# A change to a kernel

A Trainium2 kernel in raw Bass. Each change is traced through the code before it is run; then its result is given, and at the end why.

## The inputs

From the reference program:

~~~python
D_MODEL = 1024
BATCH = 1
SEQ = 512
DEPTH = 1
DEC_BATCH = 8
DEC_SEQ = 16
PAST_LEN = 128
CHUNK = 64
Q_BLOCK = 128
N_MIXERS = 2
SB_HEADS = 16
SB_HEAD_DIM = D_MODEL // SB_HEADS
RW_HEAD_DIM = 64
RW_HEADS = D_MODEL // RW_HEAD_DIM
DECAY_LORA = 64
AAA_LORA = 64
GATE_LORA = 160
N_EXPERTS = 16
N_GROUPS = 4
EXPERTS_PER_GROUP = N_EXPERTS // N_GROUPS
TOP_K = 2
D_EXPERT = 512
NORM_EPS = 1e-6
LNX_EPS = 64e-5
kernel_name = 'hybrid_stickbreak_rwkv7_grouped_moe_stream_step'
_drawn_inputs = setup_inputs
def setup_inputs(seed: int = 0) -> dict:
    key = jax.random.key(seed)
    ks = iter(jax.random.split(key, 48))
    f32 = jnp.float32
    nrm = lambda shape, scale: jax.random.normal(next(ks), shape, f32) * scale
    D = D_MODEL
    return {
        'x_prompt': nrm((BATCH, SEQ, D), 1.0),
        'x_sample': nrm((DEC_BATCH, DEC_SEQ, D), 1.0),
        'cache_sb_k': nrm((DEC_BATCH, PAST_LEN, SB_HEADS, SB_HEAD_DIM), 1.0),
        'cache_sb_v': nrm((DEC_BATCH, PAST_LEN, SB_HEADS, SB_HEAD_DIM), 1.0),
        'state_rw_wkv': nrm((DEC_BATCH, RW_HEADS, RW_HEAD_DIM, RW_HEAD_DIM), 0.5),
        'state_rw_shift': nrm((DEC_BATCH, 1, D), 1.0),
        'c_prompt': nrm((BATCH, D), 1.0),
        'c_sample': nrm((DEC_BATCH, D), 1.0),
        'ada_w': nrm((DEPTH, D, 6 * D), 0.5 * D ** -0.5),
        'ada_b': nrm((DEPTH, 6 * D), 0.02),
        'norm_mix_g': 1.0 + nrm((DEPTH, D), 0.02),
        'norm_ffn_g': 1.0 + nrm((DEPTH, D), 0.02),
        'final_norm_g': 1.0 + nrm((D,), 0.02),
        'sb_w_qkv': nrm((D, 3 * D), D ** -0.5),
        'sb_w_o': nrm((D, D), D ** -0.5),
        'rw_mu': jax.random.uniform(next(ks), (6, D), f32, 0.0, 1.0),
        'rw_w_r': nrm((D, D), D ** -0.5),
        'rw_w_k': nrm((D, D), D ** -0.5),
        'rw_w_v': nrm((D, D), D ** -0.5),
        'rw_w0': jax.random.uniform(next(ks), (D,), f32, -5.0, 0.0),
        'rw_w1': nrm((D, DECAY_LORA), D ** -0.5),
        'rw_w2': nrm((DECAY_LORA, D), 0.5 * DECAY_LORA ** -0.5),
        'rw_a0': nrm((D,), 0.3),
        'rw_a1': nrm((D, AAA_LORA), D ** -0.5),
        'rw_a2': nrm((AAA_LORA, D), 0.5 * AAA_LORA ** -0.5),
        'rw_g1': nrm((D, GATE_LORA), D ** -0.5),
        'rw_g2': nrm((GATE_LORA, D), GATE_LORA ** -0.5),
        'rw_k_k': 0.85 + nrm((D,), 0.02),
        'rw_k_a': 1.0 + nrm((D,), 0.02),
        'rw_r_k': nrm((RW_HEADS, RW_HEAD_DIM), 0.1),
        'rw_lnx_g': 1.0 + nrm((D,), 0.02),
        'rw_lnx_b': nrm((D,), 0.02),
        'rw_w_o': nrm((D, D), D ** -0.5),
        'router_w': nrm((D, N_EXPERTS), D ** -0.5),
        'router_bias': nrm((N_EXPERTS,), 0.01),
        'exp_w_gate': nrm((DEPTH, N_EXPERTS, D, D_EXPERT), D ** -0.5),
        'exp_w_up': nrm((DEPTH, N_EXPERTS, D, D_EXPERT), D ** -0.5),
        'exp_w_down': nrm((DEPTH, N_EXPERTS, D_EXPERT, D), D_EXPERT ** -0.5),
    }
def setup_inputs(seed=0):
    import zlib
    import numpy as np
    out = dict(_drawn_inputs(seed))
    spreads = {}
    factors = {'norm_mix_g': 3.01, 'final_norm_g': 2.883}
    for name, (base, spread) in spreads.items():
        noise = np.random.default_rng([zlib.crc32(name.encode()), seed]).standard_normal(out[name].shape)
        drawn = base * np.exp(spread * noise) if base else spread * noise
        out[name] = __import__('jax').numpy.asarray(drawn.astype(out[name].dtype))
    for name, factor in factors.items():
        out[name] = (out[name] * factor).astype(out[name].dtype)
    return out
~~~

## The kernel

This version passes the check below. Parts that the changes do not touch are left out, as marked.

~~~python
from contextlib import ExitStack
import concourse.bass as bass
from concourse import mybir
F32 = mybir.dt.float32
I32 = mybir.dt.int32
BF16 = mybir.dt.bfloat16
F32R = mybir.dt.float32r
ALU = mybir.AluOpType
ACT = mybir.ActivationFunctionType
AX_X = mybir.AxisListType.X
P = 128
D = 1024
KD = D // P
SEQ = 512
NS = 8
SS = 16
NSAM = NS * SS
PAST = 128
TOK = SEQ + NSAM
NT = TOK // P
NTP = SEQ // P
NC = 1 + NS
H = 16
HD = 64
NPAIR = H // 2
CW = 32
NG4 = P // CW
ADW = 512
BIAS_ROW = CW - 1
NE = 16
NGRP = 4
EPG = NE // NGRP
FE = 512
KF = FE // P
EPS = 1e-6
SCALE = HD ** -0.5
def stream_step(nc, io):
    with ExitStack() as ctx:
        build(nc, io, ctx)
def build(nc, io, ctx):
    def sb(name, shape, dt=F32, c=ctx):
        return c.enter_context(nc.sbuf_tensor(name, shape, dt))
    def next_place():
        return -(-nc.sbuf_base // 32) * 32
    def sem(name):
        return ctx.enter_context(nc.semaphore(name))
    x_tok = sb("x_tok", [P, NT, D])
    h_T_at = next_place()
    h_T = sb("h_T", [P, KD, TOK])
    ident = sb("ident", [P, P])
# ... lines 51 to 59 left out
    zero_a = sb("zero_a", [P, 1])
    phase_a = ExitStack()
    o_T_at = next_place()
    o_T = sb("o_T", [P, NPAIR, TOK], c=phase_a)
    mod_rows = sb("mod_rows", [P, 8, ADW], c=phase_a)
    ada_w_at = next_place()
    ada_w = sb("ada_w", [P, 3, KD, ADW], c=phase_a)
    w_pair_at = next_place()
    w_pair = sb("w_pair", [P, 3, KD, P], c=phase_a)
    wp_lo = nc.alloc_sbuf_tensor_at("wp_lo", [P, 3, KD, P], F32R, offset=w_pair_at, align_bytes=32)
    wp_hi = nc.alloc_sbuf_tensor_at("wp_hi", [P, 3, KD, P], F32R, offset=ada_w_at + 4 * KD * ADW, align_bytes=32)
    o_lo = nc.alloc_sbuf_tensor_at("o_lo", [P, NPAIR, TOK], F32R, offset=o_T_at, align_bytes=32)
    o_hi = nc.alloc_sbuf_tensor_at("o_hi", [P, NPAIR, TOK], F32R, offset=w_pair_at, align_bytes=32)
    wo_lo = nc.alloc_sbuf_tensor_at("wo_lo", [P, NPAIR, D], F32R, offset=ada_w_at + 4 * KD * ADW, align_bytes=32)
    wo_hi = nc.alloc_sbuf_tensor_at("wo_hi", [P, NPAIR, D // 2], F32R, offset=ada_w_at, align_bytes=32)
    h_lo = nc.alloc_sbuf_tensor_at("h_lo", [P, KD, TOK], F32R, offset=h_T_at, align_bytes=32)
    h_hi = nc.alloc_sbuf_tensor_at("h_hi", [P, KD, TOK], F32R, offset=ada_w_at + 4 * KD * (ADW + 3 * P), align_bytes=32)
    past_k = sb("past_k", [P, NS, P], c=phase_a)
    past_v = sb("past_v", [P, NS, P], c=phase_a)
    past_kT = sb("past_kT", [P, NS, P], c=phase_a)
    q_z = sb("q_z", [P, 2, TOK], c=phase_a)
    k_T = sb("k_T", [P, TOK], c=phase_a)
    v_T_at = next_place()
    v_T = sb("v_T", [P, SEQ], c=phase_a)
    qkv_s = sb("qkv_s", [P, 3, P], c=phase_a)
    k_tok = sb("k_tok", [P, NT, P], c=phase_a)
    v_tok = sb("v_tok", [P, NT, P], c=phase_a)
    ntri_at = next_place()
    ntri = sb("ntri", [P, P], c=phase_a)
    ntri_r = nc.alloc_sbuf_tensor_at("ntri_r", [P, P], F32R, offset=ntri_at, align_bytes=32)
    nones = sb("nones", [P, P], c=phase_a)
    zeros = sb("zeros", [P, D // 2], c=phase_a)
    c_T = sb("c_T", [P, KD, CW], c=phase_a)
    ZC = 6 * 512
    ZH = ZC // 2
    ew_at = next_place()
    ew_t = sb("ew_t", [P, ZC], c=phase_a)
    ew_sp = sb("ew_sp", [P, ZC], c=phase_a)
    ew_w = sb("ew_w", [P, ZC], c=phase_a)
    sp_hi = nc.alloc_sbuf_tensor_at("sp_hi", [P, ZC], F32R, offset=ew_at, align_bytes=32)
    sp_lo = nc.alloc_sbuf_tensor_at("sp_lo", [P, ZC], F32R, offset=ew_at + 8 * ZC, align_bytes=32)
    sp_sums = nc.alloc_sbuf_tensor_at("sp_sums", [P, 6 * P], F32, offset=v_T_at, align_bytes=32)
    ada_w3 = nc.alloc_sbuf_tensor_at("ada_w3", [P, KD, ADW], F32, offset=ew_at + 4 * (ZC + 2 * D), align_bytes=32)
    c_rows = mod_rows[:, 6:8, :].rearrange("p a n -> p (a n)")
    c_tmp = mod_rows[:, 4:6, :].rearrange("p a n -> p (a n)")
    in_rows = v_T[0:64, 0:P]
    xs = [ew_t[:, 0:1024], ew_t[:, 1024:2048], ew_t[:, 2048:3072], ew_sp[:, 0:1024], ew_sp[:, 1024:2048]]
    x_sq = o_T[:, :, :].rearrange("p k n -> p (k n)")[:, 0:D]
    w_o = ada_w[:, 1:3, :, :].rearrange("p a k n -> p (a k n)").rearrange("p (k n) -> p k n", n=D)
    phase_a.close()
    MAX_SLOTS = NE + 2 * TOK // P - 1
    exp_w = sb("exp_w", [P, 2, 3 * 4096])
    gate2 = sb("gate2", [P, 2, D])
    std2 = sb("std2", [P, NT])
    ones_b = sb("ones_b", [P, P], BF16)
    before_b = sb("before_b", [P, P], BF16)
    chosen_b = sb("chosen_b", [P, NT, NE], BF16)
    router_w = sb("router_w", [P, KD, CW])
    expert_sel = sb("expert_sel", [P, NE])
    logits_T = sb("logits_T", [P, P])
# ... lines 120 to 142 left out
    TAB_E, TAB_N = 0, MAX_SLOTS + 1
    TAB_F = TAB_N + 1
    TAB_G = TAB_F + MAX_SLOTS + 1
    TAB_W = TAB_G + MAX_SLOTS + 1
    TAB_L = TAB_W + MAX_SLOTS + 1
    TAB = TAB_L + 1
# ... lines 149 to 166 left out
    RING = 4
    UK = KD // RING
    w_lo = sb("w_lo", [P, RING, UK * FE], F32R)
    gate_diag = sb("gate_diag", [P, NT, 2, P])
    w_hi = nc.alloc_sbuf_tensor_at("w_hi", [P, RING, UK * FE], F32R, offset=h_T_at, align_bytes=32)
    y_rows = exp_w[:, 0, 0:NT * 2 * D].rearrange("p (t r n) -> p t r n", r=2, n=D)
    g_fin = exp_w[:, 1, 4096:4096 + D]
    g_ffn = tmp
    ZIN = -(-(MAX_SLOTS + 1) // (NPAIR - 1))
    ZOUT = -(-(MAX_SLOTS - NE - 1) // (NPAIR - 1))
    slots_in = nc.dram_tensor("slots_in", [ZIN * (NPAIR - 1) * P, D], F32, kind="Internal").ap()
    slots_out = nc.dram_tensor("slots_out", [(NE + 1 + ZOUT * (NPAIR - 1)) * P, D], F32, kind="Internal").ap()
    slots_in_z = slots_in.rearrange("(p n) (a c) -> p (n a) c", p=P, a=2)
    slots_out_z = slots_out[NE * P:, :].rearrange("(p n) (a c) -> p (n a) c", p=P, a=2)
    def zero_rows(n):
        return zeros[:, :].unsqueeze(1).to_broadcast([P, 2 * n, D // 2])
    z = ctx.enter_context(nc.psum_tensor("z", [P, ZC], F32))
    fill_ps = ctx.enter_context(nc.psum_tensor("fill_ps", [P, 2, 512], F32))
    def zb(b, a=0, e=512):
        return z[:, 512 * b + a:512 * b + e]
    def blocks_of(buf, first, step, n):
        lo = first - first % step
        return buf[:, lo:lo + step * n].rearrange("p (n c) -> p n c", c=step)[:, :, first % step:first % step + P]
# ... lines 190 to 226 left out
    wp_hi_ready = sem("wp_hi_ready")
    wp_lo_ready = sem("wp_lo_ready")
    modT_ready = sem("modT_ready")
    mod_T_mm = sem("mod_T_mm")
    ada_mm = sem("ada_mm")
    ada_kept = sem("ada_kept")
    z_ready = sem("z_ready")
    fill_ready = sem("fill_ready")
    fill_kept = sem("fill_kept")
    abs_ready = sem("abs_ready")
    exp_ready = sem("exp_ready")
    ln_ready = sem("ln_ready")
    sp_ready = sem("sp_ready")
    sp_masked = sem("sp_masked")
    keep_sum = sem("keep_sum")
    sp_hi_ready = sem("sp_hi_ready")
    sp_lo_ready = sem("sp_lo_ready")
    sums_ready = sem("sums_ready")
    tri_ready = sem("tri_ready")
    logw_ready = sem("logw_ready")
    w_ready = sem("w_ready")
    w_masked = sem("w_masked")
    o_ready = sem("o_ready")
    o_kept = sem("o_kept")
    rows_loaded = sem("rows_loaded")
    exp_loaded = [sem(f"{c}_loaded") for c in ("gate", "up", "down")]
    x_slot_loaded = sem("x_slot_loaded")
    y_slot_stored = sem("y_slot_stored")
    zeros_stored = sem("zeros_stored")
    consts_b = sem("consts_b")
    scattered = sem("scattered")
    gathered = [sem(f"gathered{t}") for t in range(NT)]
    bias_loaded = sem("bias_loaded")
    rows_mm = sem("rows_mm")
    rows_kept = sem("rows_kept")
    o_hi_ready = sem("o_hi_ready")
    o_lo_ready = sem("o_lo_ready")
# ... lines 264 to 302 left out
    def phase_b_sync(sp):
# ... lines 304 to 328 left out
        with sp.Fori(0, n) as j:
# ... lines 330 to 332 left out
            def fetch_over(i):
                sp.wait_ge(exp_loaded[i], 16 * (j + 2))
                sp.nop(nofuse=True)
                load_expert(sp, i, fetch, fetch % 2, then != after)
            sp.wait_ge(lo_ready, (2 * RING) * j + RING)
# ... lines 338 to 347 left out
        for i in range(3):
            sp.wait_ge(exp_loaded[i], 16 * (n + 2))
        sp.nop(nofuse=True)
        sp.dma_start(g_fin, io["final_norm_g"].unsqueeze(0).to_broadcast([P, D])).then_inc(rows_loaded, 16)
        for t in range(NT):
            sp.wait_ge(y_ready, t + 1)
            dst = yp_v[:, t, :] if t < NTP else ys_v
            sp.dma_start(dst, y_rows[:, t, 0, :]).then_inc(y_stored, 16)
        sp.wait_ge(y_stored, 16 * NT)
    def load_expert(sp, i, e, b, cond):
        more = {} if cond is None else {"cond": cond}
        dst = exp_w[:, bass.ds(b, 1), i * 4096:(i + 1) * 4096].rearrange("p b (k f) -> p b k f", f=(FE, FE, D)[i])
        src = io[("exp_w_gate", "exp_w_up", "exp_w_down")[i]][0].rearrange("e (k p) f -> p e k f", p=P)
        sp.dma_start(dst, src[:, bass.ds(e, 1)], **more).then_inc(exp_loaded[i], 16)
    def raw_unit(b, u):
        return exp_w[:, bass.ds(b, 1), u * UK * FE:(u + 1) * UK * FE]
    def hi_unit(act, b, u):
        act.activation(w_hi[:, u % RING, :].unsqueeze(1), raw_unit(b, u), ACT.Copy).then_inc(hi_ready, 1)
    def lo_unit(dve, b, u):
        dve.tensor_tensor(w_lo[:, u % RING, :].unsqueeze(1), raw_unit(b, u), w_hi[:, u % RING, :].bitcast(F32).unsqueeze(1),
                          ALU.subtract).then_inc(lo_ready, 1)
    def slot_expert(eng, j):
        return eng.value_load(slot_tab[0:1, bass.ds(j, 1)], min_val=0, max_val=NE - 1)
    def slot_fetched(eng, j):
        return eng.value_load(slot_tab[0:1, bass.ds(j + TAB_W, 1)], min_val=16, max_val=16 * (MAX_SLOTS + 2))
    def phase_b_pool(pool):
# ... lines 374 to 397 left out
        for r, slots in ((0, before_last), (1, n)):
            pool.wait_ge(y_slot_stored, slots * 16 + 16)
            pool.nop(nofuse=True)
            for t in range(NT):
                pool.indirect_dma_start(out=y_rows[:, t, r, :], out_offset=None, in_=slots_out[:, :],
                                        in_offset=bass.IndirectOffsetOnAxis(ap=row_i[:, t, r:r + 1], axis=0)
                                        ).then_inc(gathered[t] if r else first_gathered, 16)
    def rms(act, src, dst, done, count):
        act.activation(sq_tmp[:, :], src, ACT.Square, accum_out=dst).then_inc(sq_ready, 1)
        act.wait_ge(sq_ready, count)
        act.activation(dst, dst, ACT.Sqrt, scale=1.0 / D, bias=eps1[:, 0:1]).then_inc(done, 1)
    def phase_b_act(act):
        for k in range(NPAIR):
            if k < NPAIR - 1:
                act.wait_ge(wo_used, k + 1)
            else:
                act.wait_ge(proj_ready, NT)
            act.activation(wo_hi[:, k, :], w_o[:, k, D // 2:D], ACT.Copy).then_inc(wo_hi_ready, 1)
        for t in range(NT + 3):
            if t < NT:
                act.wait_ge(proj_added, NT + t + 1)
                rms(act, x_tok[:, t, :], std2[:, t:t + 1], std2_ready, NT + t + 1)
            if t >= 3:
                u = t - 3
                act.wait_ge(route_mm, u + 1)
                if u:
                    act.wait_ge(logits_ready, u)
                act.activation(logits_T[:, :], fill_ps[:, 1, 0:P], ACT.Copy).then_inc(route_kept, 1)
        act.activation(zero_a[:, :], eps1[:, :], ACT.Exp).then_inc(table_set, 1)
        act.wait_ge(logits_ready, NT)
# ... lines 428 to 436 left out
        act.wait_ge(table_set, 2)
        act.activation(zero_a[:, :], eps1[:, :], ACT.Copy).then_inc(y_slot_kept, 1)
        act.wait_ge(y_slot_kept, 1)
        with act.Fori(0, n) as j:
# ... lines 441 to 447 left out
            act.wait_ge(unit_used, (2 * RING) * j + RING)
            act.activation(sig[:, :], zb(0), ACT.Sigmoid).then_inc(gate_sig, 1)
            b = slot_expert(act, j + 1) % 2
            act.wait_ge(exp_loaded[0], slot_fetched(act, j + 1))
# ... lines 452 to 455 left out
            act.wait_ge(y_slot_stored, 16 * (j + 1))
            act.activation(y_slot[:, :], z[:, 1024:2048], ACT.Copy).then_inc(y_slot_kept, 1)
        for t in range(NT):
            if t:
# ... lines 460 to 463 left out
    def rest_of_wo(dve, c, k):
        cols = slice(c * D // 2, (c + 1) * D // 2)
        dve.wait_ge(wo_hi_ready, c * NPAIR + k + 1)
        dve.tensor_tensor(wo_lo[:, k, cols], w_o[:, k, cols], wo_hi[:, k, :].bitcast(F32),
                          ALU.subtract).then_inc(wo_lo_ready, 1)
    def keep_rows(dve, rs):
        for r in rs:
            kind, part = r // 2, r % 2
            dve.wait_ge(rows_mm, r + 1)
            if kind == 2:
                dve.wait_ge(rows_loaded, 48)
                dve.scalar_tensor_tensor(out=scale2[:, part, :], in0=pair_ps(r), scalar=1.0, in1=g_ffn[:, :],
                                         op0=ALU.add, op1=ALU.mult).then_inc(rows_kept, 1)
            else:
                dst = {0: gate1, 1: shift2, 3: gate2}[kind]
                dve.tensor_copy(dst[:, part, :], pair_ps(r)).then_inc(rows_kept, 1)
    def add_projected(dve, q):
        c, t = divmod(q, NT)
        cols = slice(c * D // 2, (c + 1) * D // 2)
        dve.wait_ge(proj_ready, q + 1)
        if q == 0:
            dve.wait_ge(rows_kept, 6)
        else:
            dve.wait_ge(proj_added, q)
        dve.tensor_tensor(tmp[:, cols], zb(q % 4), gate1[:, t // NTP, cols], ALU.mult).then_inc(proj_kept, 1)
        dve.wait_ge(proj_kept, q + 1)
        dve.tensor_tensor(x_tok[:, t, cols], x_tok[:, t, cols], tmp[:, cols], ALU.add).then_inc(proj_added, 1)
    def phase_b_dve(dve):
        n_step = [0]
        def step(ins):
            n_step[0] += 1
            ins.then_inc(route_step, 1)
            dve.wait_ge(route_step, n_step[0])
# ... lines 497 to 526 left out
        def ranks(v, n, out):
            for j in range(EPG):
                for lo, hi, op in ((0, j, ALU.is_gt), (j + 1, EPG, ALU.is_ge)):
                    if hi > lo:
                        ins = dve.tensor_tensor(cmp4[:, 0:n, lo:hi, j], v[:, :, j:j + 1].to_broadcast([P, n, hi - lo]),
                                                v[:, :, lo:hi], op)
            step(ins)
            step(dve.tensor_reduce(out, cmp4[:, 0:n], AX_X, ALU.add))
# ... lines 535 to 585 left out
        for r, src in ((0, sel), (1, rows)):
# ... lines 587 to 591 left out
        def keep_slotT(j):
            dve.wait_ge(x_slotT_mm, j + 1)
            rows_T = z[:, 2048:3072].rearrange("p (k c) -> p k c", c=P)
            dve.tensor_copy(x_slotT_hi[:, :, :], rows_T).then_inc(x_hi_ready, 1)
            dve.wait_ge(x_hi_ready, j + 1)
            dve.tensor_tensor(x_slotT_lo[:, :, :], rows_T, x_slotT_hi[:, :, :].bitcast(F32),
                              ALU.subtract).then_inc(x_slotT_kept, 1)
        for t in range(NT):
            for r in range(2):
# ... lines 601 to 608 left out
        with dve.Fori(0, n) as j:
# ... lines 610 to 613 left out
            dve.wait_ge(gate_sig, j + 1)
            dve.tensor_tensor(sig[:, :], sig[:, :], zb(0), ALU.mult).then_inc(sig_step, 1)
            dve.wait_ge(sig_step, j + 1)
            dve.wait_ge(unit_used, (2 * RING) * (j + 1))
            for a in range(2):
                cols = slice(a * FE // 2, (a + 1) * FE // 2)
                dve.tensor_tensor(hid[:, cols], sig[:, cols], zb(1)[:, cols], ALU.mult).then_inc(hid_ready, 1)
            for a in range(2):
                dve.wait_ge(hidT_mm, 2 * j + a + 1)
# ... lines 623 to 643 left out
    def pair_ps(r):
        b = 2 * (r % 3) if r < 6 else 2 * (7 - r)
        return z[:, 512 * b:512 * b + 1024]
    def mix_ps(t):
        return z[:, 1024 * (t % 3):1024 * (t % 3) + 1024]
    def phase_b_pe(pe):
        def acc(out, lhsT, rhs, start=False, stop=False):
            return pe.matmul(out, lhsT, rhs, start=start, stop=stop, skip_group_check=True)
        def spread(r):
            kind, part = r // 2, r % 2
            for c in range(2):
                mm = acc(pair_ps(r)[:, 512 * c:512 * c + 512], sel_tok[:, part, :], mod_rows[:, 2 * kind + c, :],
                         start=True, stop=True)
            mm.then_inc(rows_mm, 1)
# ... lines 658 to 681 left out
        def turn_h2(u):
            pe.wait_ge(h2_ready, u + 1)
            if u:
                pe.wait_ge(h2T_kept, u)
            else:
                pe.wait_ge(rows_kept, 6)
            for k in range(KD):
                mm = pe.transpose(z[:, 2048 + k * P:2048 + (k + 1) * P], h2_tok[:, u, k * P:(k + 1) * P], ident[:, :])
            mm.then_inc(h2T_mm, 1)
        def route(u):
            pe.wait_ge(h2T_kept, u + 1)
            if u:
                pe.wait_ge(route_kept, u)
            for k in range(KD):
                g = k % NG4
                mm = acc(fill_ps[CW * g:CW * g + CW, 1, 0:P], router_w[:, k, :],
                         h_T[:, k, u * P:(u + 1) * P], start=(k < NG4), stop=(k >= NG4))
            mm.then_inc(route_mm, 1)
        def sum_route(u):
            pe.wait_ge(route_kept, u + 1)
            acc(fill_ps[:, 0, NE * u:NE * (u + 1)], logits_T[:, :], expert_sel[:, :],
                start=(u == 0), stop=True).then_inc(logits_ready, 1)
        for q in range(NT):
            project_out(q)
# ... lines 706 to 725 left out
        def turn_slot(ks):
            for k in ks:
                mm = pe.transpose(z[:, 2048 + k * P:2048 + (k + 1) * P], x_slot[:, k * P:(k + 1) * P], ident[:, :])
            return mm
# ... lines 730 to 771 left out
        def mix(t, r):
            for c in range(2):
                cols = slice(512 * c, 512 * c + 512)
                mm = acc(mix_ps(t)[:, cols], gate_diag[:, t, r, :], y_rows[:, t, r, cols], start=(r == 0), stop=(r == 1))
            return mm
# ... lines 777 to 784 left out
    FILLS = 9
    block = ctx.enter_context(nc.Block())
    @block.sync
    def _(sp):
# ... lines 789 to 797 left out
        def load_pair(p, first):
            if not first:
                sp.wait_ge(fill_ready, (p - 1) * FILLS + 4)
            for c in range(3):
                sp.dma_start(w_pair[:, c], qkv_v[:, :, bass.ds(p * P + c * D, P)]).then_inc(wqkv_loaded[c], 16)
            if not first:
                sp.wait_ge(fill_ready, (p - 1) * FILLS + 6)
            sp.dma_start(past_k[:, :, :], ck_v[:, :, bass.ds(p * P, P)]).then_inc(past_k_loaded, 16)
        def store_pair(p):
            sp.wait_ge(fill_kept, (p + 1) * FILLS)
            c = bass.ds(p * P, P)
            sp.dma_start(kp_v[:, :, c], k_tok[:, 0:NTP, :]).then_inc(kv_stored, 16)
            sp.dma_start(vp_v[:, :, c], v_tok[:, 0:NTP, :]).then_inc(kv_stored, 16)
            sp.dma_start(ks_v[:, c], k_tok[:, NTP, :]).then_inc(kv_stored, 16)
            sp.dma_start(vs_v[:, c], v_tok[:, NTP, :]).then_inc(kv_stored, 16)
        load_pair(0, True)
        sp.dma_start(past_v[:, :, :], cv_v[:, :, 0:P]).then_inc(past_v_loaded, 16)
        sp.wait_ge(ada_mm, 1)
# ... lines 816 to 818 left out
        def serve_pair(p, more):
            sp.dma_start(slots_in_z[:, bass.ds(p * 2 * ZIN, 2 * ZIN), :], zero_rows(ZIN)).then_inc(zeros_stored, 16)
            sp.dma_start(slots_out_z[:, bass.ds(p * 2 * ZOUT + 2, 2 * ZOUT), :], zero_rows(ZOUT)).then_inc(zeros_stored, 16)
            store_pair(p)
            if more:
                load_pair(p + 2, False)
            sp.wait_ge(o_ready, p + 1)
            sp.dma_start(past_v[:, :, :], cv_v[:, :, bass.ds((p + 1) * P, P)]).then_inc(past_v_loaded, 16)
            sp.wait_ge(ada_mm, p + 5)
            sp.dma_start(ada_w[:, 0], ada_v[:, :, bass.ds((p + 5) * ADW, ADW)]).then_inc(ada_loaded[0], 16)
        with sp.Fori(0, NPAIR - 2) as p:
            serve_pair(p, True)
        serve_pair(NPAIR - 2, False)
        sp.wait_ge(fill_ready, NPAIR * FILLS)
# ... lines 833 to 836 left out
    def _(pool):
# ... lines 838 to 840 left out
        pool.memset(ntri[:, :], -1.0).then_inc(consts_set, 1)
        pool.memset(nones[:, :], -1.0).then_inc(consts_set, 1)
        pool.memset(eps1[:, :], EPS).then_inc(consts_set, 1)
        pool.memset(zeros[:, :], 0.0).then_inc(consts_set, 1)
# ... lines 845 to 863 left out
        def causal(buf, half):
            for first, step, n in (((0, 512, 3), (1408, 512, 1)), ((1536, 384, 2), (2048, 256, 2), (2560, 128, 2)))[half]:
                v = buf[:, first:first + P] if n == 1 else blocks_of(buf, first, step, n)
                last = pool.affine_select(out=v, in_=v, compare_op=ALU.is_gt, fill=0.0, base=0,
                                          pattern=[[0, n], [1, P]] if n > 1 else [[1, P]], channel_multiplier=-1)
            return last
        def mask(buf, ready, done, p):
            pool.wait_ge(ready, 2 * p + 1)
            pool.nop(nofuse=True)
            causal(buf, 0).then_inc(done, 1)
            pool.wait_ge(ready, 2 * p + 2)
            pool.nop(nofuse=True)
            causal(buf, 1).then_inc(done, 1)
            pool.wait_ge(done, 3 * p + 2)
            pool.nop(nofuse=True)
            v = buf[:, 2560:2816].rearrange("p (a s q) -> p a s q", a=2, s=NS)
            pool.affine_select(out=v, in_=v, compare_op=ALU.is_ge, fill=0.0, base=0,
                               pattern=[[0, 2], [-SS, NS], [0, SS]], channel_multiplier=1).then_inc(done, 1)
        with pool.Fori(0, NPAIR) as p:
            mask(ew_sp, sp_ready, sp_masked, p)
            mask(ew_w, w_ready, w_masked, p)
        phase_b_pool(pool)
    @block.scalar
    def _(act):
# ... lines 888 to 895 left out
        for t in range(NT):
            act.wait_ge(rstd_ready, 1)
            act.activation(xs[t], x_tok[:, t, :], ACT.Copy, scale=rstd[:, t:t + 1]).then_inc(xs_ready, 1)
        def split_w(p, cs=range(3)):
            for c in cs:
                act.wait_ge(wqkv_loaded[c], 16 * (p + 1))
                act.activation(wp_hi[:, c], w_pair[:, c], ACT.Copy).then_inc(wp_hi_ready, 1)
        act.wait_ge(ada_mm, 3)
        split_w(0, [0])
        for k in range(KD):
            act.wait_ge(hT_ready, k + 1)
            act.activation(h_hi[:, k, 0:SEQ], h_T[:, k, 0:SEQ], ACT.Copy).then_inc(h_hi_ready, 1)
        split_w(0, [1, 2])
        act.wait_ge(hT_ready, KD + 2 * KD)
        act.activation(h_hi[:, :, SEQ:TOK], h_T[:, :, SEQ:TOK], ACT.Copy).then_inc(h_hi_ready, 1)
        split_w(1)
        def attend(p, split, last=False):
            halves = (slice(0, ZH), slice(ZH, ZC))
            for i, a in enumerate(halves):
                act.wait_ge(abs_ready, 2 * p + i + 1)
                act.activation(ew_t[:, a], ew_t[:, a], ACT.Exp, scale=-1.0).then_inc(exp_ready, 1)
            for i, a in enumerate(halves):
                act.wait_ge(exp_ready, 2 * p + i + 1)
                act.activation(ew_t[:, a], ew_t[:, a], ACT.Ln, bias=1.0).then_inc(ln_ready, 1)
            for i, a in enumerate(halves):
                act.wait_ge(sp_masked, 3 * p + (1, 3)[i])
                act.activation(sp_hi[:, a], ew_sp[:, a], ACT.Copy).then_inc(sp_hi_ready, 1)
            if last:
                act.wait_ge(fill_ready, NPAIR * FILLS)
                act.wait_ge(o_kept, NPAIR - 1)
                for k in range(NPAIR - 2):
                    act.activation(o_hi[:, k, :], o_T[:, k, :], ACT.Copy).then_inc(o_hi_ready, 1)
            act.wait_ge(logw_ready, p + 1)
            for a in halves:
                act.activation(ew_w[:, a], z[:, a], ACT.Exp).then_inc(w_ready, 1)
            if last:
                act.wait_ge(wo_loaded, 16)
                act.wait_ge(ada_mm, 4 + NPAIR)
                for k in range(NPAIR):
                    act.activation(wo_hi[:, k, :], w_o[:, k, 0:D // 2], ACT.Copy).then_inc(wo_hi_ready, 1)
            act.wait_ge(o_ready, p + 1)
            act.activation(o_T[:, bass.ds(p, 1), 0:SEQ], zb(0).unsqueeze(1), ACT.Copy)
            act.activation(o_T[:, bass.ds(p, 1), SEQ:TOK], zb(1, 0, P).unsqueeze(1), ACT.Copy).then_inc(o_kept, 1)
            if split:
                split_w(p + 2)
            if last:
                for k in (NPAIR - 2, NPAIR - 1):
                    act.wait_ge(o_kept, k + 2)
                    act.activation(o_hi[:, k, :], o_T[:, k, :], ACT.Copy).then_inc(o_hi_ready, 1)
        with act.Fori(0, NPAIR - 2) as p:
            attend(p, True)
        attend(NPAIR - 2, False)
        attend(NPAIR - 1, False, last=True)
        phase_b_act(act)
    @block.vector
    def _(dve):
        dve.wait_ge(silu_sig, 1)
        dve.tensor_tensor(c_rows[0:NC, :], c_rows[0:NC, :], c_tmp[0:NC, :], ALU.mult).then_inc(silu_ready, 1)
        dve.wait_ge(setup_T, 1)
        dve.wait_ge(consts_set, 9)
        dve.tensor_copy(c_T[:, :, 0:NC], fill_ps[:, 0, 0:KD * NC].rearrange("p (k c) -> p k c", c=NC)).then_inc(setup_T_used, 1)
        dve.tensor_copy(ada_bT[:, :], fill_ps[:, 0, 128:128 + 6 * KD]).then_inc(setup_T_used, 1)
        dve.tensor_copy(norm_gT[:, :], fill_ps[:, 0, 128 + 6 * KD:128 + 8 * KD]).then_inc(setup_T_used, 1)
        dve.wait_ge(consts_set, 11)
        dve.tensor_copy(ntri_r[:, :], ntri[:, :]).then_inc(tri_ready, 1)
        dve.wait_ge(std_ready, 1)
        dve.reciprocal(rstd[:, :], rstd[:, :]).then_inc(rstd_ready, 1)
        for j in range(4):
            dve.wait_ge(ada_mm, j + 1)
            dve.tensor_copy(mod_rows[:, j, :], fill_ps[:, 1, :]).then_inc(ada_kept, 1)
        dve.wait_ge(mod_T_mm, 1)
        dve.tensor_tensor(mod_T[:, :, :], fill_ps[:, 0, 0:2 * KD * NC].rearrange("p (k c) -> p k c", c=NC),
                          ada_bT[:, 0:2 * KD].unsqueeze(2).to_broadcast([P, 2 * KD, NC]), ALU.add).then_inc(small_dve, 1)
        dve.wait_ge(small_dve, 1)
        dve.scalar_tensor_tensor(out=scale_T[:, :, :], in0=mod_T[:, KD:2 * KD, :], scalar=1.0,
                                 in1=norm_gT[:, 0:KD].unsqueeze(2).to_broadcast([P, KD, NC]),
                                 op0=ALU.add, op1=ALU.mult).then_inc(modT_ready, 1)
        dve.wait_ge(modT_ready, 1)
        def split_w(p, cs=range(3)):
            for c in cs:
                dve.wait_ge(wp_hi_ready, 3 * p + c + 1)
                dve.tensor_tensor(wp_lo[:, c], w_pair[:, c], wp_hi[:, c].bitcast(F32), ALU.subtract).then_inc(wp_lo_ready, 1)
        for k in range(KD + 1):
            if k < KD:
                dve.wait_ge(xsT_ready, k + 1)
                dve.tensor_scalar(h_T[:, k, 0:SEQ], zb(k % 6), scale_T[:, k, 0:1], mod_T[:, k, 0:1],
                                  ALU.mult, ALU.add).then_inc(hT_ready, 1)
            if k == 1:
                split_w(0, [0])
            if k >= 1:
                dve.wait_ge(h_hi_ready, k)
                dve.tensor_tensor(h_lo[:, k - 1, 0:SEQ], h_T[:, k - 1, 0:SEQ], h_hi[:, k - 1, 0:SEQ].bitcast(F32),
                                  ALU.subtract).then_inc(h_lo_ready, 1)
        split_w(0, [1, 2])
        def keep(p, f):
            dve.wait_ge(fill_ready, p * FILLS + f + 1)
            src = fill_ps[:, f % 2, :]
            blocks = src.rearrange("p (s k) -> p s k", k=P)
            if f == 0:
                dve.tensor_scalar(q_z[0:HD, 0, 0:SEQ], src[0:HD, :], SCALE, None, ALU.mult)
                ins = dve.tensor_scalar(q_z[HD:P, 1, 0:SEQ], src[HD:P, :], SCALE, None, ALU.mult)
            elif f == 1:
                ins = dve.tensor_copy(k_T[:, 0:SEQ], src)
            elif f == 2:
                ins = dve.tensor_copy(v_T[:, :], src)
            elif f == 3:
                ins = dve.tensor_copy(qkv_s[:, :, :], blocks[:, 0:3])
# ... lines 1003 to 1008 left out
            elif f == 8:
                dve.tensor_copy(k_tok[:, NTP, :], qkv_s[:, 1, :])
                dve.tensor_copy(v_tok[:, NTP, :], qkv_s[:, 2, :])
                dve.tensor_scalar(q_z[0:HD, 0, SEQ:TOK], src[0:HD, 0:P], SCALE, None, ALU.mult)
                dve.tensor_scalar(q_z[HD:P, 1, SEQ:TOK], src[HD:P, 0:P], SCALE, None, ALU.mult)
                ins = dve.tensor_copy(k_T[:, SEQ:TOK], src[:, P:2 * P])
            ins.then_inc(fill_kept, 1)
        keep(0, 0)
        for a in range(2):
# ... lines 1018 to 1020 left out
            for k in range(4 * a, 4 * a + 4):
                hv = h_T[:, k, SEQ:TOK].rearrange("p (s q) -> p s q", q=SS)
                src = zb(2 + a, 128 * (k % 4), 128 * (k % 4) + 128).rearrange("p (s q) -> p s q", q=SS)
                dve.tensor_tensor(hv, src, scale_T[:, k, 1:NC].unsqueeze(2).to_broadcast([P, NS, SS]),
                                  ALU.mult).then_inc(hT_ready, 1)
        for k in range(KD):
            hv = h_T[:, k, SEQ:TOK].rearrange("p (s q) -> p s q", q=SS)
            dve.wait_ge(hT_ready, KD + k + 1)
            dve.tensor_tensor(hv, hv, mod_T[:, k, 1:NC].unsqueeze(2).to_broadcast([P, NS, SS]),
                              ALU.add).then_inc(hT_ready, 1)
        dve.wait_ge(h_hi_ready, KD + 1)
        dve.tensor_tensor(h_lo[:, :, SEQ:TOK], h_T[:, :, SEQ:TOK], h_hi[:, :, SEQ:TOK].bitcast(F32),
                          ALU.subtract).then_inc(h_lo_ready, 1)
        def keep_slice(p):
            dve.wait_ge(ada_mm, p + 5)
            dve.tensor_copy(mod_rows[:, bass.ds(p, 1), :], fill_ps[:, 1, :].unsqueeze(1)).then_inc(ada_kept, 1)
        def rest_of_o(k):
            dve.wait_ge(o_hi_ready, k + 1)
            dve.tensor_tensor(o_lo[:, k, :], o_T[:, k, :], o_hi[:, k, :].bitcast(F32), ALU.subtract).then_inc(o_lo_ready, 1)
        last_q = sp_sums[:, 0:2 * P].rearrange("p (h c) -> p h c", h=2)
        two_q = sp_sums[:, 2 * P:6 * P].rearrange("p (h c) -> p h c", h=2)
        def attend(p, more, split):
            halves = (slice(0, ZH), slice(ZH, ZC))
            for i, a in enumerate(halves):
                dve.wait_ge(z_ready, 2 * p + i + 1)
                dve.tensor_scalar(ew_t[:, a].bitcast(I32), z[:, a].bitcast(I32), 0x7FFFFFFF, None,
                                  ALU.bitwise_and).then_inc(abs_ready, 1)
            if more:
                keep(p + 1, 0)
            else:
                keep_slice(p)
            for i, a in enumerate(halves):
                dve.wait_ge(ln_ready, 2 * p + i + 1)
                dve.scalar_tensor_tensor(out=ew_sp[:, a], in0=z[:, a], scalar=0.0, in1=ew_t[:, a],
                                         op0=ALU.max, op1=ALU.add).then_inc(sp_ready, 1)
            if more:
                keep(p + 1, 1)
            dve.wait_ge(sp_hi_ready, 2 * p + 1)
            dve.tensor_tensor(sp_lo[:, halves[0]], ew_sp[:, halves[0]], sp_hi[:, halves[0]].bitcast(F32),
                              ALU.subtract).then_inc(sp_lo_ready, 1)
            dve.wait_ge(sp_masked, 3 * p + 3)
            dve.tensor_tensor(last_q, blocks_of(ew_sp, 2048 + P, 256, 2), blocks_of(ew_sp, 1408, 512, 2),
                              ALU.add).then_inc(sums_ready, 1)
            dve.tensor_tensor(two_q[:, :, 0:P], blocks_of(ew_sp, 1024 + P, 512, 2), blocks_of(ew_sp, 2048, 256, 2),
                              ALU.add).then_inc(sums_ready, 1)
            dve.wait_ge(sums_ready, 3 * p + 1)
            dve.tensor_tensor(two_q[:, :, P:2 * P], blocks_of(ew_sp, 1024 + 2 * P, 512, 2), last_q,
                              ALU.add).then_inc(sums_ready, 1)
            dve.wait_ge(sp_hi_ready, 2 * p + 2)
            dve.tensor_tensor(sp_lo[:, halves[1]], ew_sp[:, halves[1]], sp_hi[:, halves[1]].bitcast(F32),
                              ALU.subtract).then_inc(sp_lo_ready, 1)
            if more:
                dve.wait_ge(logw_ready, p + 1)
                for f in range(2, 6):
                    keep(p + 1, f)
            if not more:
                for k in range(NPAIR - 2):
                    rest_of_o(k)
                for k in range(NPAIR):
                    rest_of_wo(dve, 0, k)
            if more:
                dve.wait_ge(kv_stored, 64 * (p + 1))
                dve.wait_ge(o_ready, p + 1)
                for f in range(6, 9):
                    keep(p + 1, f)
                keep_slice(p)
            else:
                for k in (NPAIR - 2, NPAIR - 1):
                    rest_of_o(k)
            if split:
                split_w(p + 2)
# ... lines 1092 to 1095 left out
        with dve.Fori(0, NPAIR - 2) as p:
            attend(p, True, True)
        attend(NPAIR - 2, True, False)
        attend(NPAIR - 1, False, False)
        phase_b_dve(dve)
    @block.tensor
    def _(pe):
        def ada_slice(src, out):
            for k in range(KD):
                g = k % NG4
                mm = pe.matmul(out[CW * g:CW * g + CW, :], c_T[:, k, :], src[:, k, :],
                               start=(k < NG4), stop=(k >= NG4), skip_group_check=True)
            return mm
        def transposes(srcs, out):
            for i, s in enumerate(srcs):
                mm = pe.transpose(out[:, i * P:(i + 1) * P], s, ident[:, :])
            return mm
# ... lines 1113 to 1118 left out
        def slice_by_channel(j):
            pe.wait_ge(ada_kept, j + 1)
            for k in range(4 * j, 4 * j + 4):
                mm = pe.matmul(fill_ps[:, 0, k * NC:(k + 1) * NC], mod_rows[:, j, (k % 4) * P:(k % 4 + 1) * P],
                               sum_sel[:, :], start=(k == 0), stop=True, skip_group_check=True)
            return mm
        pe.wait_ge(setup_T_used, 3)
        for j in range(4):
# ... lines 1127 to 1132 left out
            if j in (1, 2):
                pe.wait_ge(xs_ready, NT)
                for k in range(3 * j - 3, 3 * j):
                    transposes([xs[t][:, k * P:(k + 1) * P] for t in range(NTP)], zb(k)).then_inc(xsT_ready, 1)
        slice_by_channel(3).then_inc(mod_T_mm, 1)
        for k in (6, 7):
            pe.wait_ge(hT_ready, k - 5)
            transposes([xs[t][:, k * P:(k + 1) * P] for t in range(NTP)], zb(k % 6)).then_inc(xsT_ready, 1)
        def project(p, f, first=False):
            out = fill_ps[:, f % 2, :]
# ... lines 1143 to 1168 left out
            elif f < 8:
                src = (k_T, v_T)[f - 6]
                mm = transposes([src[:, t * P:(t + 1) * P] for t in range(NTP)], out)
            else:
                mm = transposes([qkv_s[:, 0, :], qkv_s[:, 1, :]], out)
            mm.then_inc(fill_ready, 1)
        def acc(out, lhsT, rhs, start=False, stop=False):
            return pe.matmul(out, lhsT, rhs, start=start, stop=stop, skip_group_check=True)
        def acc(out, lhsT, rhs, start=False, stop=False):
            return pe.matmul(out, lhsT, rhs, start=start, stop=stop, skip_group_check=True)
        def scores(p):
            pe.wait_ge(fill_kept, (p + 1) * FILLS)
            pe.wait_ge(o_kept, p + 1)
            def late(h):
                acc(zb(2 + h, 0, 384), k_T[:, P:2 * P], q_z[:, h, P:SEQ], start=True)
                return acc(zb(2 + h, 384, 512), k_T[:, 3 * P:4 * P], q_z[:, h, 3 * P:SEQ])
            for h in range(2):
                acc(zb(h), k_T[:, 0:P], q_z[:, h, 0:SEQ], start=True)
            late(0).then_inc(z_ready, 1)
            late(1)
            acc(zb(4), k_T[:, 2 * P:3 * P], q_z[:, :, 2 * P:SEQ], start=True)
            acc(zb(5, 0, 256), k_T[:, SEQ:TOK], q_z[:, :, SEQ:TOK], start=True)
            past = zb(5, 256, 512).rearrange("p (h s q) -> p h s q", h=2, s=NS)
            for s in range(NS):
                mm = acc(past[:, :, s, :], past_kT[:, s, :], q_z[:, :, SEQ + SS * s:SEQ + SS * (s + 1)])
            mm.then_inc(z_ready, 1)
        def keep_sums(p):
            pe.wait_ge(tri_ready, 1)
            for b in range(6):
                if b % 3 == 0:
                    pe.wait_ge(sp_lo_ready, 2 * p + 1 + b // 3)
                acc(zb(b), ntri_r[:, :], sp_hi[:, 512 * b:512 * b + 512])
                acc(zb(b), ntri_r[:, :], sp_lo[:, 512 * b:512 * b + 512])
            pe.wait_ge(sums_ready, 3 * p + 3)
            for h in range(2):
                k1, k2, k3 = 1024 + 512 * h, 2048 + 256 * h, 1408 + 512 * h
                for dst, src in ((512 * h + 128, ew_sp[:, k1:k1 + P]), (512 * h + 256, sp_sums[:, 2 * P * (h + 1):2 * P * (h + 2)]),
                                 (k1 + 128, ew_sp[:, k2:k2 + P]), (k1 + 256, sp_sums[:, P * h:P * (h + 1)]),
                                 (k2 + 128, ew_sp[:, k3:k3 + P])):
                    acc(z[:, dst:dst + src.shape[1]], nones[:, :], src)
            acc(zb(5, 256, 512), nones[:, :], ew_sp[:, 2560:2816], stop=True).then_inc(logw_ready, 1)
        def values(p):
            pe.wait_ge(w_masked, 3 * p + 3)
            pe.wait_ge(past_v_loaded, 16 * (p + 1))
            for kb in range(NTP):
                for h in range(2):
                    src = (512 * h, 1024 + 512 * h, 2048 + 256 * h, 1408 + 512 * h)[kb]
                    n = SEQ - kb * P
                    acc(z[HD * h:HD * h + HD, kb * P:SEQ], v_tok[:, kb, HD * h:HD * h + HD],
                        ew_w[:, src:src + n], start=(kb == 0))
            for h in range(2):
                acc(z[HD * h:HD * h + HD, 512:640], v_tok[:, NTP, HD * h:HD * h + HD],
                    ew_w[:, 2560 + P * h:2688 + P * h], start=True)
            for s in range(NS):
                for h in range(2):
                    c = 2816 + P * h + SS * s
                    mm = acc(z[HD * h:HD * h + HD, 512 + SS * s:512 + SS * (s + 1)],
                             past_v[:, s, HD * h:HD * h + HD], ew_w[:, c:c + SS])
            mm.then_inc(o_ready, 1)
        def attend(p, more):
            def modulate():
                pe.wait_ge(ada_loaded[0], 16 * (p + 2))
                ada_slice(ada_w[:, 0], fill_ps[:, 1, :]).then_inc(ada_mm, 1)
            scores(p)
            if more:
                for f in range(3):
                    project(p + 1, f)
            else:
                pe.wait_ge(ada_kept, p + 4)
                modulate()
            keep_sums(p)
            if more:
                for f in range(3, 6):
                    project(p + 1, f)
            values(p)
            if more:
                for f in range(6, 9):
                    project(p + 1, f)
            if more:
                pe.wait_ge(fill_kept, (p + 1) * FILLS + 8)
                modulate()
        project(0, 0, first=True)
        for a in range(2):
            pe.wait_ge(hT_ready, 3 + a)
            transposes([xs[NTP][:, k * P:(k + 1) * P] for k in range(4 * a, 4 * a + 4)],
                       zb(2 + a)).then_inc(xsT_ready, 1)
        for f in range(1, FILLS):
            project(0, f, first=True)
        with pe.Fori(0, NPAIR - 1) as p:
            attend(p, True)
        attend(NPAIR - 1, False)
        phase_b_pe(pe)
_INS = ["x_prompt", "x_sample", "cache_sb_k", "cache_sb_v", "c_prompt", "c_sample", "ada_w", "ada_b",
        "norm_mix_g", "norm_ffn_g", "final_norm_g", "sb_w_qkv", "sb_w_o", "router_w", "router_bias",
        "exp_w_gate", "exp_w_up", "exp_w_down"]
_OUTS = {"y_prompt": (1, SEQ, D), "y_sample": (NS, SS, D), "k_prompt": (1, SEQ, H, HD), "v_prompt": (1, SEQ, H, HD),
         "k_sample": (NS, SS, H, HD), "v_sample": (NS, SS, H, HD)}
def kernel(**inputs):
# ... lines 1267 to 1271 left out
    for name in _INS:
        a = _np.ascontiguousarray(inputs[name])
        arrays[f"in_{name}"] = a
        io[name] = nc.dram_tensor(f"in_{name}", a.shape, mybir.dt.from_np(a.dtype), kind="ExternalInput").ap()
    for name, shape in _OUTS.items():
        io[name] = nc.dram_tensor(f"out_{name}", shape, F32, kind="ExternalOutput").ap()
# ... lines 1278 to 1282 left out
~~~

## The check

Each version is built for the chip and then run in the instruction-level simulator with its race detector on. The run must end, and the outputs must be finite and agree with the reference within bounds. A version can fail by a data race, a semaphore race, a deadlock, NaN or inf, wrong values, a read of memory that it has not written, or a refusal by the build. The simulator fills memory that was never written with NaN and refuses most reads of bytes that still belong to an earlier tile.

## Change 1, to the kernel above

~~~diff
--- before.py
+++ after.py
@@ -76,18 +76,22 @@
     h_hi = nc.alloc_sbuf_tensor_at("h_hi", [P, KD, TOK], F32R, offset=ada_w_at + 4 * KD * (ADW + 3 * P), align_bytes=32)
     past_k = sb("past_k", [P, NS, P], c=phase_a)
     past_v = sb("past_v", [P, NS, P], c=phase_a)
+    past_kT_at = next_place()
     past_kT = sb("past_kT", [P, NS, P], c=phase_a)
     q_z = sb("q_z", [P, 2, TOK], c=phase_a)
     k_T = sb("k_T", [P, TOK], c=phase_a)
     v_T_at = next_place()
     v_T = sb("v_T", [P, SEQ], c=phase_a)
     qkv_s = sb("qkv_s", [P, 3, P], c=phase_a)
+    sb("sums_end", [P, P], c=phase_a)
     k_tok = sb("k_tok", [P, NT, P], c=phase_a)
     v_tok = sb("v_tok", [P, NT, P], c=phase_a)
     ntri_at = next_place()
     ntri = sb("ntri", [P, P], c=phase_a)
     ntri_r = nc.alloc_sbuf_tensor_at("ntri_r", [P, P], F32R, offset=ntri_at, align_bytes=32)
+    nones_at = next_place()
     nones = sb("nones", [P, P], c=phase_a)
+    nones_r = nc.alloc_sbuf_tensor_at("nones_r", [P, P], F32R, offset=nones_at, align_bytes=32)
     zeros = sb("zeros", [P, D // 2], c=phase_a)
     c_T = sb("c_T", [P, KD, CW], c=phase_a)
     ZC = 6 * 512
@@ -98,7 +102,9 @@
     ew_w = sb("ew_w", [P, ZC], c=phase_a)
     sp_hi = nc.alloc_sbuf_tensor_at("sp_hi", [P, ZC], F32R, offset=ew_at, align_bytes=32)
     sp_lo = nc.alloc_sbuf_tensor_at("sp_lo", [P, ZC], F32R, offset=ew_at + 8 * ZC, align_bytes=32)
-    sp_sums = nc.alloc_sbuf_tensor_at("sp_sums", [P, 6 * P], F32, offset=v_T_at, align_bytes=32)
+    sp_sums = nc.alloc_sbuf_tensor_at("sp_sums", [P, 2, 4 * P], F32, offset=v_T_at, align_bytes=32)
+    sums_lo = nc.alloc_sbuf_tensor_at("sums_lo", [P, 2, 4 * P], F32R, offset=v_T_at, align_bytes=32)
+    sums_hi = nc.alloc_sbuf_tensor_at("sums_hi", [P, 2, 4 * P], F32R, offset=past_kT_at, align_bytes=32)
     ada_w3 = nc.alloc_sbuf_tensor_at("ada_w3", [P, KD, ADW], F32, offset=ew_at + 4 * (ZC + 2 * D), align_bytes=32)
     c_rows = mod_rows[:, 6:8, :].rearrange("p a n -> p (a n)")
     c_tmp = mod_rows[:, 4:6, :].rearrange("p a n -> p (a n)")
@@ -242,6 +248,8 @@
     sp_hi_ready = sem("sp_hi_ready")
     sp_lo_ready = sem("sp_lo_ready")
     sums_ready = sem("sums_ready")
+    sums_hi_ready = sem("sums_hi_ready")
+    sums_lo_ready = sem("sums_lo_ready")
     tri_ready = sem("tri_ready")
     logw_ready = sem("logw_ready")
     w_ready = sem("w_ready")
@@ -920,6 +928,9 @@
             for i, a in enumerate(halves):
                 act.wait_ge(sp_masked, 3 * p + (1, 3)[i])
                 act.activation(sp_hi[:, a], ew_sp[:, a], ACT.Copy).then_inc(sp_hi_ready, 1)
+            act.activation(sums_hi[:, :, 0:P], blocks_of(ew_sp, 2048, 256, 2), ACT.Copy).then_inc(sums_hi_ready, 1)
+            act.wait_ge(sums_ready, 3 * p + 3)
+            act.activation(sums_hi[:, :, P:4 * P], sp_sums[:, :, P:4 * P], ACT.Copy).then_inc(sums_hi_ready, 1)
             if last:
                 act.wait_ge(fill_ready, NPAIR * FILLS)
                 act.wait_ge(o_kept, NPAIR - 1)
@@ -958,6 +969,7 @@
         dve.tensor_copy(norm_gT[:, :], fill_ps[:, 0, 128 + 6 * KD:128 + 8 * KD]).then_inc(setup_T_used, 1)
         dve.wait_ge(consts_set, 11)
         dve.tensor_copy(ntri_r[:, :], ntri[:, :]).then_inc(tri_ready, 1)
+        dve.tensor_copy(nones_r[:, :], nones[:, :]).then_inc(tri_ready, 1)
         dve.wait_ge(std_ready, 1)
         dve.reciprocal(rstd[:, :], rstd[:, :]).then_inc(rstd_ready, 1)
         for j in range(4):
@@ -1037,8 +1049,8 @@
         def rest_of_o(k):
             dve.wait_ge(o_hi_ready, k + 1)
             dve.tensor_tensor(o_lo[:, k, :], o_T[:, k, :], o_hi[:, k, :].bitcast(F32), ALU.subtract).then_inc(o_lo_ready, 1)
-        last_q = sp_sums[:, 0:2 * P].rearrange("p (h c) -> p h c", h=2)
-        two_q = sp_sums[:, 2 * P:6 * P].rearrange("p (h c) -> p h c", h=2)
+        last_q = sp_sums[:, :, P:2 * P]
+        two_q = sp_sums[:, :, 2 * P:4 * P]
         def attend(p, more, split):
             halves = (slice(0, ZH), slice(ZH, ZC))
             for i, a in enumerate(halves):
@@ -1069,6 +1081,12 @@
             dve.wait_ge(sp_hi_ready, 2 * p + 2)
             dve.tensor_tensor(sp_lo[:, halves[1]], ew_sp[:, halves[1]], sp_hi[:, halves[1]].bitcast(F32),
                               ALU.subtract).then_inc(sp_lo_ready, 1)
+            dve.wait_ge(sums_hi_ready, 2 * p + 1)
+            dve.tensor_tensor(sums_lo[:, :, 0:P], blocks_of(ew_sp, 2048, 256, 2), sums_hi[:, :, 0:P].bitcast(F32),
+                              ALU.subtract).then_inc(sums_lo_ready, 1)
+            dve.wait_ge(sums_hi_ready, 2 * p + 2)
+            dve.tensor_tensor(sums_lo[:, :, P:4 * P], sp_sums[:, :, P:4 * P], sums_hi[:, :, P:4 * P].bitcast(F32),
+                              ALU.subtract).then_inc(sums_lo_ready, 1)
             if more:
                 dve.wait_ge(logw_ready, p + 1)
                 for f in range(2, 6):
@@ -1193,20 +1211,23 @@
                 mm = acc(past[:, :, s, :], past_kT[:, s, :], q_z[:, :, SEQ + SS * s:SEQ + SS * (s + 1)])
             mm.then_inc(z_ready, 1)
         def keep_sums(p):
-            pe.wait_ge(tri_ready, 1)
+            pe.wait_ge(tri_ready, 2)
             for b in range(6):
                 if b % 3 == 0:
                     pe.wait_ge(sp_lo_ready, 2 * p + 1 + b // 3)
                 acc(zb(b), ntri_r[:, :], sp_hi[:, 512 * b:512 * b + 512])
                 acc(zb(b), ntri_r[:, :], sp_lo[:, 512 * b:512 * b + 512])
-            pe.wait_ge(sums_ready, 3 * p + 3)
+            for sp in (sp_hi, sp_lo):
+                acc(blocks_of(z, 2048 + P, 256, 2), nones_r[:, :], blocks_of(sp, 1408, 512, 2))
+                acc(zb(5, 256, 512), nones_r[:, :], sp[:, 2560:2816])
             for h in range(2):
-                k1, k2, k3 = 1024 + 512 * h, 2048 + 256 * h, 1408 + 512 * h
-                for dst, src in ((512 * h + 128, ew_sp[:, k1:k1 + P]), (512 * h + 256, sp_sums[:, 2 * P * (h + 1):2 * P * (h + 2)]),
-                                 (k1 + 128, ew_sp[:, k2:k2 + P]), (k1 + 256, sp_sums[:, P * h:P * (h + 1)]),
-                                 (k2 + 128, ew_sp[:, k3:k3 + P])):
-                    acc(z[:, dst:dst + src.shape[1]], nones[:, :], src)
-            acc(zb(5, 256, 512), nones[:, :], ew_sp[:, 2560:2816], stop=True).then_inc(logw_ready, 1)
+                acc(zb(h, P, 2 * P), nones_r[:, :].bitcast(F32), ew_sp[:, 1024 + 512 * h:1024 + 512 * h + P])
+            pe.wait_ge(sums_lo_ready, 2 * p + 2)
+            for h in range(2):
+                for sums in (sums_hi, sums_lo):
+                    acc(zb(h, 2 * P, 4 * P), nones_r[:, :], sums[:, h, 2 * P:4 * P])
+                    mm = acc(zb(2 + h, P, 3 * P), nones_r[:, :], sums[:, h, 0:2 * P], stop=(h == 1))
+            mm.then_inc(logw_ready, 1)
         def values(p):
             pe.wait_ge(w_masked, 3 * p + 3)
             pe.wait_ge(past_v_loaded, 16 * (p + 1))
~~~

### Trace

1. The hunks in order.
- Allocation: `past_kT_at`; a spare `sums_end` [P, P] after `qkv_s`; `nones_r` (F32R) over `nones`.
- `sp_sums` becomes [P, 2, 512] at `v_T_at`; `sums_lo` (F32R) lies over it; `sums_hi` (F32R) lies over `past_kT`.
- Semaphores `sums_hi_ready`, `sums_lo_ready`.
- ScalarE `attend`: two copies into `sums_hi`, one wait on `sums_ready`.
- VectorE setup: in-place copy into `nones_r`, a second increment of `tri_ready`.
- `last_q`, `two_q` re-sliced.
- VectorE `attend`: two subtractions into `sums_lo`.
- `keep_sums`: `tri_ready` 2, new matmuls into banks 0 to 5, the wait on `sums_ready` replaced by one on `sums_lo_ready`.

2. Extents per partition. `sp_sums` needs 2·512·4 = 4096 B. `v_T` 2048 + `qkv_s` 1536 + `sums_end` 512 = 4096, so it ends where `k_tok` begins. `sums_hi` needs 4096 B and `past_kT` is 8·128·4 = 4096 B. Head 0 of `sp_sums` is `v_T`; head 1 is `qkv_s` plus `sums_end`. Growth is 512 B; the total cannot be formed, since allocations are left out.

3. Semaphore counts. ScalarE adds 2 to `sums_hi_ready` per trip; VectorE waits for 1, 2 at p=0, for 7, 8 at p=3 and 15, 16 at p=7. `sums_lo_ready` gains 2 per trip and TensorE waits for 2, 8, 16. `sums_ready` gains 3 and ScalarE waits for 3, 12, 24. Each has one incrementing engine, whose queue the Trainium skill, "PSUM — Partial Sum Buffer", gives as strict FIFO. `tri_ready` ends at 2 and is waited for only at 2 in the printed lines.

4. Is there a cycle? ScalarE's wait on `sums_ready` needs the three VectorE adds, which need `sp_hi_ready` 2p+1 and `sp_masked` 3p+3. Both `sp_hi` copies come before the ScalarE wait. VectorE's waits on `sums_hi_ready` follow its adds, and its wait on `logw_ready` follows both `sums_lo` writes. At p=7 the `last` block comes after the new copies. The chain runs forward on every trip.

5. `sums_hi` over `past_kT`. Can the first copy overtake the readers in `scores(p)`? The last `past_kT` matmul carries `z_ready` 2p+2, and matmuls complete in program order per the Trainium skill, "TensorE: Matmul & The Clock Gate". That leads to `abs_ready` 2p+2, which ScalarE waits for earlier in the same `attend`. The source, columns 2048:2176 and 2304:2432 of `ew_sp`, is masked by `causal(buf, 1)` and covered by `act.wait_ge(sp_masked, 3 * p + 3)` on the preceding copy. The refill of `past_kT` is in left-out lines of `keep`. The printed `keep` handles f = 0 to 3 and 8, `project` uses 6 and 7 for `k_T` and `v_T`, and every `keep(p + 1, f)` call with f ≥ 2 in VectorE's `attend` stands behind `dve.wait_ge(logw_ready, p + 1)`. That increment sits on the last matmul that reads `sums_hi`, and the VectorE reads of `sums_hi` come before TensorE's wait on `sums_lo_ready` 2p+2. The overwrite is ordered.

6. `sp_sums` and `sums_lo` over `v_T` and `qkv_s`. The region grows from 3072 B to 4096 B, so it newly covers `qkv_s[:, 2, :]` (head 1, columns 256:384). Its printed reader is `dve.tensor_copy(v_tok[:, NTP, :], qkv_s[:, 2, :])` in `keep(p+1, 8)`. The last instruction of that keep increments `fill_kept`, `scores(p+1)` waits for `(p + 1) * FILLS` in its own numbering, and `z_ready` then gates VectorE's next `attend`. The TensorE transposes of `v_T` and `qkv_s` in `project` f = 7, 8 precede that `scores` as well. In the other direction `keep(p+1, 2)` and `keep(p+1, 3)` wait on `logw_ready`, which is after the last read of `sums_lo`.

7. Written before read? `sp_sums[:, :, P:4P]` is filled by `last_q` (128:256) and `two_q` (256:384, 384:512) for both heads. This includes `sums_end`, written by the third add before ScalarE's wait at 3p+3. `sums_lo[:, :, 0:P]` is written by the first subtraction and never read as `sp_sums`. The second subtraction is in place with the same pattern. It reads VectorE's own adds through `sums_ready` 3p+3, then ScalarE, then `sums_hi_ready` 2p+2, and that increment also ends ScalarE's read of `sp_sums`. TensorE reads under the names `sums_hi` and `sums_lo`, both fully written under those names.

8. `nones_r`. `dve.wait_ge(consts_set, 11)` precedes the copy. The memset of `nones` directly follows that of `ntri` on GpSimd, two before `zeros`. The full count is in left-out lines. After the copy the printed lines never read `nones`; the one float32 use goes through `nones_r[:, :].bitcast(F32)`, the name last written. The value −1.0 is exact.

9. Values, old against new, h = 0 and 1.
- Old dst 512h+128 from `ew_sp[k1:k1+P]`: new `zb(h, P, 2P)` with the same source.
- Old 512h+256, 256 wide, from `two_q[h]`: new `zb(h, 2P, 4P)` from `sums[:, h, 2P:4P]`, which is `two_q`.
- Old k1+128 from `ew_sp[k2:k2+P]` and k1+256 from `last_q[h]`: new `zb(2+h, P, 3P)` from `sums[:, h, 0:2P]`. `blocks_of(ew_sp, 2048, 256, 2)` yields 2048 and 2304, equal to k2.
- Old k2+128 from k3: `blocks_of(z, 2176, 256, 2)` has lo = 2048 and yields 2176 and 2432, both in bank 4. `blocks_of(sp, 1408, 512, 2)` has lo = 1024, offset 384, and yields 1408 and 1920, equal to k3.
- `zb(5, 256, 512)` from 2560:2816, as hi plus lo.
All terms match, and hi + lo restores each float32 value.

10. Accumulation bits. No new matmul has `start`. Each target column was written in `scores(p)` after its bank's `start=True`, so the bits are set and the matmuls add. The skill's PSUM page states that the last-matmul flag has no effect, so `stop=(h == 1)` on two matmuls changes no bits.

11. The removed `pe.wait_ge(sums_ready, 3 * p + 3)`. The moving operands read between its old place and the new wait are `sp_hi` and `sp_lo` at 1408 to 2816 and `ew_sp` at 1024:1152 and 1536:1664. `sp_lo_ready` 2p+2, waited at b = 3, follows `sp_hi_ready` 2p+2, which follows `sp_masked` 3p+3. VectorE's reads of `z` for `ew_sp` precede the masks, so no bank is shared at that time.

12. Operand legality. The F32R matmuls pair an F32R stationary with an F32R moving operand, each produced by an engine write typed F32R, on 128 partitions, 256 columns, within one bank. The float32 matmul pairs a bitcast F32 view with F32 `ew_sp`. The bank 4 matmul has a three-dimensional output and moving pattern of runs of 128 elements. The Trainium skill does not say whether float32r limits that form.

13. Weighing. Counts, orders and terms all close. The riskiest new access is ScalarE's write of `sums_hi` over `past_kT`, closed by `act.wait_ge(abs_ready, 2 * p + i + 1)` on one side and `dve.wait_ge(logw_ready, p + 1)` on the other. Remaining doubt lies in the 512 B of space and the strided F32R matmul at build time. The forecast is a pass.

Verdict before the run: it passes the check (chance of passing: 77 in 100).

### Result

The version passed the check.

## Why change 1 passed

A near version read memory that it had not written, or went out of bounds:

~~~text
RuntimeError: Attempt to read data for sbuf tensor nones (id: 43) accessed memory that's potentially conflicting with
  - nones_r_58 (line 94, 
~~~

From that version to this one:

~~~diff
--- before.py
+++ after.py
@@ -1222,5 +1222,5 @@
                 acc(zb(5, 256, 512), nones_r[:, :], sp[:, 2560:2816])
             for h in range(2):
-                acc(zb(h, P, 2 * P), nones[:, :], ew_sp[:, 1024 + 512 * h:1024 + 512 * h + P])
+                acc(zb(h, P, 2 * P), nones_r[:, :].bitcast(F32), ew_sp[:, 1024 + 512 * h:1024 + 512 * h + P])
             pe.wait_ge(sums_lo_ready, 2 * p + 2)
             for h in range(2):
~~~

The fragile spot is the aliasing of `nones`. The change places `nones_r` on the same bytes and adds `dve.tensor_copy(nones_r[:, :], nones[:, :]).then_inc(tri_ready, 1)`. After that copy the bytes were last written under the name `nones_r`.

The rule comes from the check and the message, not from a skill page: the simulator refuses most reads of bytes that belong to another tile. The near version kept `acc(zb(h, P, 2 * P), nones[:, :], ...)` in `keep_sums`, and the message names that pair: a read of `nones` "potentially conflicting with" `nones_r_58`. The original kernel also read `nones[:, :]` in `keep_sums`, but it had no `nones_r`, so the GpSimd memset under `nones` was the last printed write.

This version keeps the float32 matmul on `ew_sp` and takes its stationary operand as `nones_r[:, :].bitcast(F32)`: the name last written, viewed in the dtype of the moving operand. `pe.wait_ge(tri_ready, 2)` orders all `nones_r` reads after the copy. The bytes should hold −1.0 under either name, so the refused read would likely be harmless on a chip (not run).

Another new overlay, `sums_hi` over `past_kT`, is held by `act.wait_ge(abs_ready, 2 * p + i + 1)` and `dve.wait_ge(logw_ready, p + 1)`. The simulator pass settles nothing about the chip.

The trace in hindsight. Step 8 decided it: the float32 use "goes through `nones_r[:, :].bitcast(F32)`, the name last written". One detail of step 5 is false: the `logw_ready` increment sits on a matmul that reads `sums_lo` (h = 1, into bank 3), not on the last one that reads `sums_hi`. That matmul comes later in the same TensorE order, so the ordering still holds. Step 13 ranked `sums_hi` over `past_kT` as the riskiest access, while the near version broke on `nones`.

Steps resting on left-out lines: step 2 (the SBUF total), step 5 (the refill of `past_kT` in `keep`, placed by elimination at f ≥ 2) and step 8 (whether `consts_set` 11 covers the memset of `nones`).

The result settles, for the build and the simulator only, the 512 B of growth, the strided F32R matmul into bank 4, and those two orderings.

To carry over. When a change lays a second tensor name over existing SBUF bytes and writes through it, as with an F32R alias, list every later read of those bytes and check that each uses the name last written, with a bitcast where another dtype is needed.
